# A change to a kernel

A Trainium2 kernel in raw Bass. Each change is traced through the code before it is run; then its result is given, and at the end why.

## The inputs

From the reference program:

~~~python
D_MODEL = 1024
BATCH = 1
SEQ = 256
DEPTH = 2
CTX_LEN = 256
GRID_W = 64
HEAD_DIM = 64
A_Q_HEADS = 6
A_KV_HEADS = 2
F_GROUPS = 4
F_GROUP_CH = 64
C_Q_HEADS = 6
C_KV_HEADS = 2
WINDOW = 128
Q_BLOCK = 128
ROPE_THETA = 10000.0
AXIS_ROT = HEAD_DIM // 2
D_FF = -(-8 * D_MODEL // (3 * 256)) * 256
NORM_EPS = 1e-6
NEG_INF = -1e30
Q_A_W = A_Q_HEADS * HEAD_DIM
KV_A_W = A_KV_HEADS * HEAD_DIM
F_W = F_GROUPS * F_GROUP_CH
Q_C_W = C_Q_HEADS * HEAD_DIM
KV_C_W = C_KV_HEADS * HEAD_DIM
IN_WIDTH = Q_A_W + 2 * KV_A_W + F_W + Q_C_W + 2 * KV_C_W
MIX_WIDTH = Q_A_W + F_W + Q_C_W
RMS_EPS = 1e-6
N_BRANCH = 3
A_HEADS = 6
A_WIDTH = A_HEADS * HEAD_DIM
A_BLOCK = 256
A_TOPK = 3
A_QCHUNK = 32
B_HEADS = 6
B_WIDTH = B_HEADS * HEAD_DIM
B_KV_DIM = HEAD_DIM
B_TOPK = 256
B_IDX_HEADS = 4
B_IDX_DIM = HEAD_DIM
B_QCHUNK = 128
C_GROUPS = ((128, 1), (512, 4), (2048, 16))
C_SLOTS = 4
C_HEADS = C_SLOTS * len(C_GROUPS)
C_WIDTH = C_SLOTS * HEAD_DIM
C_BLOCK = 128
def setup_inputs(seed=0):
    out = dict(first_inputs(seed))
    for name, value in second_inputs(seed + 1).items():
        if name != "x":
            out[name + "_2"] = value
    return out
def setup_inputs(seed=0):
    import zlib
    import numpy as np
    out = dict(_drawn_inputs(seed))
    spreads = {}
    factors = {'b_ada': 2.869,
     'g_mix': 3.531,
     'q_norm': 8.0,
     'k_norm': 8.0,
     'sink': 8.0,
     'norm_g_2': 3.952,
     'final_norm_g_2': 2.824}
    for name, (base, spread) in spreads.items():
        noise = np.random.default_rng([zlib.crc32(name.encode()), seed]).standard_normal(out[name].shape)
        drawn = base * np.exp(spread * noise) if base else spread * noise
        out[name] = jnp.asarray(drawn.astype(out[name].dtype))
    for name, factor in factors.items():
        out[name] = (out[name] * factor).astype(out[name].dtype)
    return out
~~~

## The kernel

This version passes the check below. Parts that the changes do not touch are left out, as marked.

~~~python
from contextlib import ExitStack
import numpy as np
import concourse.bass as bass
from concourse import mybir
ALU = mybir.AluOpType
ACT = mybir.ActivationFunctionType
AX = mybir.AxisListType
F32 = mybir.dt.float32
F32R = mybir.dt.float32r
P = 128
D = 1024
KC = D // P
HD = 64
SEQ = 256
NT = SEQ // P
DEPTH = 2
# ... lines 17 to 29 left out
class Count:
    def __init__(self):
        self.n = {}
    def next(self, sem, k=1):
        self.n[id(sem)] = self.n.get(id(sem), 0) + k
        return self.n[id(sem)]
    def now(self, sem):
        return self.n.get(id(sem), 0)
FIRST_BLOCKS = [
    dict(pieces=[(0, 512)], kind="qk", norm=True, chunk=0),
    dict(pieces=[(896, 1408)], kind="qk", norm=False, chunk=4),
# ... lines 41 to 46 stand in the diff
    dict(pieces=[(0, 512)], kind="qk", norm=False, chunk=0),
    dict(pieces=[(512, 768), (1536, 1792)], kind="qk", norm=False, chunk=4),
    dict(pieces=[(2756, 3268)], kind="qk", norm=False, chunk=13),
    dict(pieces=[(3268, 3780)], kind="qk", norm=False, chunk=17),
    dict(pieces=[(3780, 4292)], kind="qk", norm=False, chunk=21),
    dict(pieces=[(4292, 4676)], kind="v", off=452),
    dict(pieces=[(4676, 5060)], kind="v", off=836),
# ... lines 54 to 70 left out
def ada_plan():
    rounds, unit, ops, kept = [], 0, 0, 0
    for r, blocks in enumerate(ADA_ROUNDS):
        found = []
# ... lines 75 to 85 left out
def proj_jobs(blocks, tiles, kv_tiles=()):
    out = []
    for b, blk in enumerate(blocks):
        w = width(blk["pieces"])
        for t in list(tiles) + list(kv_tiles):
            lo = 384 if t in kv_tiles and blk["kind"] == "qk" else 0
            out.append((b, t, lo, w))
    return out
BESIDE_AT = [[0, 2, 4, 6, 8, 9, 11, 12, 14, 15, 17, 18, 20, 21, 27, 31, 35, 39, 43, 46, 49, 52],
# ... lines 95 to 100 left out
def build_program(nc, a, consts, out):
    ctx = ExitStack()
    with ctx:
# ... lines 104 to 110 left out
        def within(name, of, at, shape, dt=F32):
            return nc.alloc_sbuf_tensor_at(name, shape, dt, offset=where[of] + at)
        def sem(name):
            return ctx.enter_context(nc.semaphore(name))
        where = {}
        resid = sb("resid", [P, 2 * NT, D])
        scr = sb("scr", [P, 2 * NT, D])
        hTh = sb("hTh", [P, KC, 4 * P], F32R)
        hTl = sb("hTl", [P, KC, 4 * P], F32R)
# ... lines 120 to 122 left out
        qkT = sb("qkT", [P, 25 * SEQ])
# ... lines 124 to 128 left out
        rope1 = sb("rope1", [P, NT, 128])
# ... lines 130 to 142 left out
        qkg = sb("qkg", [P, 2, DEPTH, HD])
# ... lines 144 to 151 left out
        hrs = sb("hrs", [P, 2, 8])
# ... lines 153 to 158 left out
        rs = within("rs", "scr", 0, [P, 2, 512])
        rcos = within("rcos", "scr", 4096, [P, 2, 512])
# ... lines 161 to 166 stand in the diff
        ffh = within("ffh", "work", 0, [P, 2, 2, 512], F32R)
        ffl = within("ffl", "work", 8192, [P, 2, 2, 512], F32R)
# ... lines 169 to 195 left out
        ps = [psum[:, i, :] for i in range(8)]
        PJ, SC, TP = (0, 1, 2), (3, 4), (5, 6)
        TURN, OUT, BESIDE = (4, 5), 6, 7
        DOWN_LAST = (4, 5, 6, 7, 0, 1, 2, 3)
        WIDE = (4, 0, 1, 2, 3)
# ... lines 201 to 247 left out
        def splits_beside(step, l, second=None):
# ... lines 249 to 298 left out
        group_done = sem("group_done")
        evac_act = sem("evac_act")
        evac_dve = sem("evac_dve")
        sq_ready = sem("sq_ready")
        hms_ready = sem("hms_ready")
        hrs_ready = sem("hrs_ready")
        hnormed = sem("hnormed")
        rcos_ready = sem("rcos_ready")
        roped_ready = sem("roped_ready")
        tp_done = sem("tp_done")
        tp_evac = sem("tp_evac")
# ... lines 310 to 316 left out
        turned = sem("turned")
# ... lines 318 to 348 left out
        X, C = (0, 1), (2, 3)
        program = [("ada", 0), ("norm1", 0), ("proj1", 0), ("att1", 0), ("wout1", 0), ("norm1b", 0), ("ffn", 0),
                   ("norm1", 1), ("proj1", 1), ("att1", 1), ("wout1", 1), ("norm1b", 1), ("ffn", 1)]
        for l in range(DEPTH):
            program += [("norm2", l), ("proj2", l), ("gates2", l), ("att2", l), ("merge2", l), ("wout2", l)]
# ... lines 354 to 361 stand in the diff
        def kT1(j, base, lo, hi):
            return qkT[:, 0:8 * 512].rearrange("p (c n) -> p c n", n=512)[base:base + HD, j, lo:hi]
        def T2(j, base, lo, hi):
            return qkT[:, :].rearrange("p (c n) -> p c n", n=SEQ)[base:base + HD, j, lo:hi]
        v1 = vals[:, 0:4 * 512].rearrange("p (t n) -> p t n", t=4)
        v2 = vals[:, 0:2 * 1220].rearrange("p (t n) -> p t n", t=2)
        def pairs_first(l):
            found = []
# ... lines 370 to 386 left out
        def pairs_second():
            found, last = [], []
# ... lines 389 to 412 left out
        for step, l in program:
# ... lines 414 to 470 left out
        def plan_wide(w, pieces, n_groups):
            plan(wide_loads(w, pieces, len(units), 0), half_used, plan_count.next(half_used), 4 * width(pieces))
            plan(wide_loads(w, pieces, len(units), 1), group_done, plan_count.next(group_done, n_groups),
                 4 * width(pieces))
# ... lines 475 to 483 left out
        for step, l in program:
            if step in ("ada", "att1"):
                for n, (la, b) in enumerate(ADA_HEAD if step == "ada" else ADA_BESIDE[l]):
# ... lines 487 to 489 left out
                    if step == "ada" and n in (1, 3):
                        pieces = FIRST_BLOCKS[0]["pieces"]
                        done = (half_used, 1) if n == 1 else (group_done, len(tiles_of(l)))
                        plan(wide_loads(a["w_in"][l], pieces, len(units), n // 3), done[0],
# ... lines 494 to 504 stand in the diff
                    behind_ada[len(units)] = plan_count.now(ada_half)
# ... lines 506 to 528 left out
            if step == "ffn":
                nt = len(tiles_of(l))
                ffn_first[l] = (len(units), plan_count.now(gu_done), plan_count.now(down_done))
                order = [("g", 0), ("u", 0)]
# ... lines 533 to 558 left out
        block = ctx.enter_context(nc.Block())
# ... lines 560 to 668 left out
        def _(pe):
# ... lines 670 to 753 left out
                turn_rows("norm1", 0, 0, tiles=(0,))
# ... lines 755 to 759 left out
                turn_rows("norm1", 0, 0, (0, 1), tiles=(1,))
                ada_spread(*made[1])
                turn_rows("norm1", 0, 0, (2, 3), tiles=(1,))
            def start_between():
                made = []
                def sums(n, at):
                    unit[0] = FIRST_UNITS[0] + 1 + 2 * (n - 2)
                    made.append(ada_sums(*ADA_HEAD[n], at))
                def in_front_of_context():
                    ada_spread(*made.pop(0))
                    turn_rows("norm1", 0, 1, (0, 1), by_tile=False)
                    sums(3, 2)
                return {(0, 1): lambda: sums(2, 1), (0, 2): in_front_of_context,
                        (0, 3): lambda: ada_spread(*made.pop(0), 5),
                        (1, 1): lambda: turn_rows("norm1", 0, 1, (2, 3), by_tile=False)}
# ... lines 775 to 784 left out
            def turn_rows(step, l, s, pairs=range(KC // 2), tiles=(0, 1), by_tile=True):
                order = [(n, kk) for n in tiles for kk in pairs]
                if not by_tile:
                    order = [(n, kk) for kk in pairs for n in tiles]
                for n, kk in order:
                    pe.wait_ge(diag_ready, diag0[0] + 2 * s + n + 1)
                    b = norm_banks(step, l, s)[kk]
                    o = bank(b) if n == 0 else ps[b]
                    for x, k in enumerate(bank_rows(step, l)[kk]):
                        mm = pe.matmul(o[:, SEQ * x + P * n:SEQ * x + P * n + P],
                                       resid[:, 2 * s + n, P * k:P * k + P], diag[:, 2 * s + n, :],
                                       start=True, stop=True, skip_group_check=True)
                    if n == 1:
                        mm.then_inc(xnT_done, 1)
                        freed[b] = (hT_ready, row0[0] + rows_place(step, l, s, bank_rows(step, l)[kk][1]))
            def norm(streams, step, l):
# ... lines 801 to 803 left out
            def narrow(u, k0, k1, rhs, free, at=None, halves=(0, 1)):
# ... lines 805 to 811 left out
                                     (hi[:, k, P * f:P * f + P], lo[:, k, P * f:P * f + P]), rhs(k),
                                     k == k0, k == k1 - 1)
# ... lines 814 to 820 stand in the diff
                        in_front[hf, n]()
                    if hf == arrived:
                        have_parts(us[hf])
                        arrived += 1
                    hi, lo = parts(split_of[us[hf]], w)
                    lhs, c0, c1 = groups[n]
                    if hf == 0:
                        banks.append(ring[pj[0] % len(ring)])
                        pj[0] += 1
                        bank(banks[n])
                    for k in range(4):
# ... lines 832 to 843 stand in the diff
                            between()
            def rows_at(step, l, s, k):
                pe.wait_ge(hT_ready, row0[0] + rows_place(step, l, s, k))
            def turn(n_chunks, source, free=tp_evac):
                b = TP[tpn[0] % 2]
                tpn[0] += 1
                o = bank(b)
                for n in range(n_chunks):
                    mm = pe.transpose(o[:, P * n:P * n + P], source(n), ident[:, :])
# ... lines 853 to 864 stand in the diff
                def turn_roped(leave=0):
                    while len(ready) > leave:
                        v, slot, lo, chunks = ready.pop(0)
                        pe.wait_ge(roped_ready, v)
                        for c0 in range(0, chunks, 4):
                            turn(min(4, chunks - c0), lambda n: roped[:, slot, lo + P * (c0 + n):lo + P * (c0 + n) + P])
                def between_halves(b):
                    if blocks is SECOND_BLOCKS:
                        turn_roped(1 if b == 1 else 0)
                    elif b == 2:
                        turn_roped(2)
                    if blocks is SECOND_BLOCKS and b in AGAIN:
                        turn_normed(AGAIN[b])
                    if blocks is SECOND_BLOCKS and b - 1 in INDEX_AT:
                        index_scores(*INDEX_AT[b - 1])
                def turns_in_front(b):
                    if blocks is SECOND_BLOCKS:
                        return {}
                    if b == 1:
                        return {(1, 1): lambda: turn_roped(3), (1, 2): lambda: turn_roped(2)}
                    return {(0, 1): lambda: turn_roped(4), (1, 2): turn_roped}
# ... lines 886 to 899 stand in the diff
                            n_roped[0] += 1
                            ready.append((n_roped[0], nq % 2, lo, 5 if blk.get("dup") else (hi - lo) // P))
# ... lines 902 to 909 stand in the diff
                    nk = u["nk"]
                    o = u["logits"]
# ... lines 912 to 923 left out
                def turn_probs(u):
                    pe.wait_ge(prob_ready, 2 * u["step"] + 2)
                    for n in range(u["turns"]):
                        at = TURN[(u["turn0"] + n) % 2]
                        o = bank(at)
                        chunks = min(4, 2 * u["w"] // P - 4 * n)
# ... lines 930 to 932 left out
                        mm.then_inc(turned, 1)
# ... lines 934 to 948 left out
                for i in range(len(steps) + lag + 1):
                    if i < len(steps):
                        logits(steps[i])
# ... lines 952 to 957 stand in the diff
                        values(steps[i - lag - 1])
                    next(beside, None)
# ... lines 960 to 1107 left out
            def index_scores(t, h0):
                pe.wait_ge(tp_evac, index_turns[0])
# ... lines 1110 to 1121 left out
            for step, l in program:
                if step == "ada":
                    start_up()
                if step in ("norm1", "norm1b") and (step, l) != ("norm1", 0):
                    if (step, l) != ("norm1b", 0):
                        norm({"norm1": 2, "norm1b": 1}[step], step, l)
# ... lines 1128 to 1143 stand in the diff
                    pj[0] = 0
                    pe.wait_ge(hT_ready, row0[0] + 12)
                    for _ in GATE_UNITS:
                        gate_groups()
                if step == "att2":
                    if l == 0:
                        pe.wait_ge(masks2_rounded, 1)
                    pe.wait_ge(tp_evac, c.now(tp_evac))
                    attention(att[step, l], True, merge_gates(), ready2[0])
                if step == "wout1":
                    pe.wait_ge(mix_split, pairs_until("att1", l) - 3)
                    pe.wait_ge(mixT_ready, c.now(mixT_ready) - 1)
                    def last_mixed():
                        pe.wait_ge(mix_split, pairs_until("att1", l))
                        pe.wait_ge(mixT_ready, c.now(mixT_ready))
# ... lines 1159 to 1179 left out
        def _(act):
# ... lines 1181 to 1197 left out
            def split_ahead(ahead=SPLIT):
                while n_split[0] < min(n_used[0] + ahead, barriers[passed[0]]):
                    w = n_split[0]
                    u, m, _, _ = splits[w]
                    act.wait_ge(*loaded(u))
                    if w >= SPLIT:
                        act.wait_ge(*splits[w - SPLIT][2:])
                    act.activation(wh[:, w % SPLIT, 0:m], raw[:, u % RING, 0:m], ACT.Copy).then_inc(hi_ready, 1)
                    n_split[0] += 1
            def evac_group(dst, src, fn=ACT.Copy, ring=PJ, scale=1.0):
# ... lines 1208 to 1210 left out
                act.activation(dst, ps[b][:, src[0]:src[1]], fn, scale=scale).then_inc(evac_act, 1)
            def evac_turn(dst, n_chunks):
                act.wait_ge(tp_done, c.next(tp_done))
                b = TP[tpn[0] % 2]
                tpn[0] += 1
                act.activation(dst, ps[b][:, 0:P * n_chunks].rearrange("p (c n) -> p c n", n=P), ACT.Copy)\
                    .then_inc(tp_evac, 1)
            def proj(blocks, jobs, first, l=0):
                pj[0] = 0
                ring = WIDE if first else PJ
                def root(t):
                    return 1.0 if first else rstd[:, t if l else 2 + t:t + 1 if l else 3 + t]
                ready, fresh = [], []
                nq = 0
                def keep_roped(entry):
                    chunk, t, lo, chunks = entry
                    n = 4 * P if first else SEQ
                    view = qkT[:, 0:(8 if first else 25) * n].rearrange("p (c n) -> p c n", n=n)
# ... lines 1229 to 1232 left out
                for b, blk in enumerate(blocks):
# ... lines 1234 to 1238 left out
                    if not first and b == 1:
                        keep_roped(ready.pop(0))
# ... lines 1241 to 1248 stand in the diff
                            n_used[0] += 1
                            split_ahead()
                        if blk["kind"] == "qk":
                            n_qk[0] += 1
                            if nq >= 2:
                                act.wait_ge(roped_ready, n_qk[0] - 2)
                            if blk["norm"]:
                                act.wait_ge(group_done, c.now(group_done) + 1)
                                act.activation(rcos[:, nq % 2, lo:hi], ps[ring[pj[0] % len(ring)]][:, 0:hi - lo],
                                               ACT.Square).then_inc(sq_ready, 1)
# ... lines 1259 to 1271 left out
                    if (b, l, first) == (6, 0, False):
                        act.wait_ge(masks_loaded, 16)
                        act.activation(masks2r[:, :, :, :], masks2, ACT.Copy).then_inc(masks2_rounded, 1)
# ... lines 1275 to 1280 left out
                    ready, fresh = fresh, []
                    while len(ready) > (2 if len(mine) == 4 or b == 0 else 0):
                        keep_roped(ready.pop(0))
# ... lines 1284 to 1289 stand in the diff
                    nonlocal gate
                    act.wait_ge(group_done, c.next(group_done))
                    act.activation(mgate[gate], ps[BESIDE], ACT.Copy).then_inc(evac_act, 1)
                    gate += 1
                    n_used[0] += 1
                def probs(i):
                    u, s = steps[i], i % 4
                    act.wait_ge(shift_ready, u["step"] + 1)
                    if i >= u["score_after"]:
                        act.wait_ge(turned, steps[i - u["score_after"]]["turn1"])
# ... lines 1300 to 1305 left out
                def keep_turned(j):
# ... lines 1307 to 1310 left out
                    for n in range(u["turns"]):
                        m = min(512, 2 * u["w"] - 512 * n)
                        act.wait_ge(turned, u["turn0"] + n + 1)
# ... lines 1314 to 1376 left out
            def norm(streams, which, l, step):
# ... lines 1378 to 1430 left out
                    return
                for s in range(streams):
# ... lines 1433 to 1438 stand in the diff
                    if step == "norm1" and s == 0:
                        split_ahead(2)
# ... lines 1441 to 1452 left out
            def norm2(l):
# ... lines 1454 to 1526 left out
            for step, l in program:
# ... lines 1528 to 1533 left out
                if step == "final":
                    norm_rows(0, step, l)
                    act.wait_ge(last_gained, 1)
# ... lines 1537 to 1544 stand in the diff
                    attention(att[step, l], splits_beside(step, l), False,
                              BESIDE_AT[l][ada_slots(l):])
                if step in ("wout1", "wout2"):
                    tiles = tiles_of(l) if step == "wout1" else X
# ... lines 1549 to 1556 left out
                if step == "gates2":
                    pj[0] = 0
                    for k in range(4):
                        evac_group(gsil[:, 2 * k:2 * k + 2, :].rearrange("p c n -> p (c n)"), (0, 512), ACT.Silu,
                                   ring=WIDE)
# ... lines 1562 to 1582 left out
        def _(dve):
            c = Count()
            pj, scn = [0], [0]
            def link(ins):
                ins.then_inc(dve_chain, 1)
                dve.wait_ge(dve_chain, c.next(dve_chain))
            def own(ins, s):
                ins.then_inc(s, 1)
                dve.wait_ge(s, c.next(s))
            n_split, n_used, passed = [0], [0], [1]
            def split_ahead(ahead=SPLIT):
                while n_split[0] < min(n_used[0] + ahead, barriers[passed[0]]):
                    rest(splits[n_split[0]][0], 0)
                    n_split[0] += 1
# ... lines 1597 to 1671 left out
            def norm(streams, which, l, step):
# ... lines 1673 to 1685 left out
                def rows(s, pairs):
                    at = slice(SEQ * s, SEQ * s + SEQ)
                    for kk in pairs:
                        hi = hTh[:, 2 * kk:2 * kk + 2, at]
                        if kk in from_act(step, l, s):
                            slot = value_slot(kk)
                            c.next(hTh_ready, 2)
                            dve.wait_ge(hval_ready, c.next(hval_ready, 2))
                        else:
                            slot = hval[:, 0, :]
                            dve.wait_ge(hTh_ready, c.next(hTh_ready, 2))
                            p_ = ps[norm_banks(step, l, s)[kk]]
                            for x in range(2):
                                k = 2 * kk + x
                                dve.tensor_scalar(slot[:, SEQ * x:SEQ * x + SEQ], p_[:, SEQ * x:SEQ * x + SEQ],
                                                  scl[:, l, which, k, s:s + 1], mod[:, l, 3 * which, k, s:s + 1],
                                                  ALU.mult, ALU.add).then_inc(dve_chain, 1)
                            dve.wait_ge(dve_chain, c.next(dve_chain, 2))
                        own(dve.tensor_tensor(hTl[:, 2 * kk:2 * kk + 2, at], slot.rearrange("p (k n) -> p k n", k=2),
                                              hi.bitcast(F32), ALU.subtract), hT_ready)
# ... lines 1706 to 1718 left out
                for s in range(streams):
                    if (step, l) == ("norm1b", 1):
                        make_diag(s, (1,))
# ... lines 1722 to 1727 stand in the diff
                    if step == "norm1" and s == 0:
                        split_ahead(2)
# ... lines 1730 to 1733 left out
            def low_pairs(pairs, banks, at, scale):
                for kk in pairs:
                    dve.wait_ge(hTh_ready, c.next(hTh_ready, 2))
                    for x in range(2):
                        k = 2 * kk + x
                        ins = dve.scalar_tensor_tensor(
# ... lines 1740 to 1744 left out
            def norm2(l):
                banks = norm_banks("norm2", l, 0)
# ... lines 1747 to 1770 left out
            def head_squares(n, lo, hi):
                h = (hi - lo) // HD
                dve.wait_ge(sq_ready, c.next(sq_ready))
                link(dve.tensor_reduce(hss[:, n % 2, 0:h], rcos[:, n % 2, lo:hi].rearrange("p (h d) -> p h d", d=HD),
                                       AX.X, ALU.add))
                own(dve.tensor_scalar(hss[:, n % 2, 0:h], hss[:, n % 2, 0:h], 1.0 / HD, EPS, ALU.mult, ALU.add),
                    hms_ready)
            def proj(blocks, jobs, first, l):
                nq = 0
                n_normed = sum(blocks[b].get("norm", False) for b, _, _, _ in jobs)
                for b, t, lo, hi in jobs:
                    blk = blocks[b]
                    c.next(evac_act)
# ... lines 1784 to 1791 stand in the diff
                        if t == 1 and not first:
                            n_used[0] += 1
# ... lines 1794 to 1801 left out
                    nh = (hi - lo) // HD
                    dve.wait_ge(evac_act, c.now(evac_act))
                    if blk["norm"]:
# ... lines 1805 to 1808 left out
                        dve.wait_ge(hrs_ready, c.next(hrs_ready))
# ... lines 1810 to 1818 left out
                    if nq >= 2:
                        dve.wait_ge(tp_done, tp_of[s])
                    roped_in = t in X
                    if roped_in:
                        table = (rope1 if first else rope2)[:, t, 64:128]
# ... lines 1824 to 1843 left out
                    for n, (s0, s1, dst, pat) in enumerate(segs):
                        def view(x):
                            return x.rearrange(pat["pattern"], v=2, g=3) if pat else x
                        if roped_in:
                            ins = dve.tensor_tensor(dst, view(rcos[:, s, s0:s1]), view(rsin[:, s0:s1]), ALU.add)
# ... lines 1849 to 1857 left out
                    if t == 1 and not first:
# ... lines 1859 to 1861 left out
                        if b in INDEX_AT:
                            if b == 3:
                                link(dve.tensor_scalar(iw16[:, :, :], v2[:, :, SV_IW:SV_IW + 4], IDX_SCALE, None,
                                                       ALU.mult))
# ... lines 1866 to 1871 stand in the diff
                scn[0] += 1
                return ps[b]
            def attention(steps, second, splits_at, beside=None):
                def shifts(i):
# ... lines 1876 to 1882 left out
                    if u["sink"] is None:
                        dve.tensor_scalar(shift[:, s, :], smax[:, s, :], -SCALE, None, ALU.mult).then_inc(shift_ready, 1)
# ... lines 1885 to 1890 left out
                def shares(i):
# ... lines 1892 to 1897 left out
                    for x in range(2):
                        p = u["score"][:, x * u["w"]:x * u["w"] + u["w"]]
                        dve.tensor_scalar(p, p, share[:, s, x:x + 1], None, ALU.mult).then_inc(prob_ready, 1)
# ... lines 1901 to 2185 left out
            for step, l in program:
# ... lines 2187 to 2195 left out
                if step == "norm1b":
                    norm(len(tiles_of(l)) // 2, 1, l, step)
                if step == "norm2":
# ... lines 2199 to 2207 stand in the diff
                    proj(SECOND_BLOCKS, jobs2, False, l)
                    c.next(group_done, len(jobs2))
# ... lines 2210 to 2233 left out
        def _(pool):
# ... lines 2235 to 2287 left out
            def head_roots(n, h):
                pool.wait_ge(hms_ready, c.next(hms_ready))
                pool.tensor_tensor(hrs[:, n % 2, 0:h], hss[:, n % 2, 0:h], mhalf[:, 0:h], ALU.pow)\
                    .then_inc(hrs_ready, 1)
            def proj(blocks, jobs, first):
                nq = 0
                n_normed = sum(blocks[b].get("norm", False) for b, _, _, _ in jobs)
                for b, t, lo, hi in jobs:
                    blk = blocks[b]
# ... lines 2297 to 2301 left out
                    nh = (hi - lo) // HD
# ... lines 2303 to 2307 left out
                    if t in X:
                        if blk["norm"]:
                            pool.wait_ge(hnormed, c.next(hnormed))
                        else:
                            pool.wait_ge(evac_act, c.now(evac_act))
                            if nq >= 2:
                                pool.wait_ge(roped_ready, nr[0] - 1)
                        table = (rope1 if first else rope2)[:, t, 0:64]
                        v = src.rearrange("p (h d) -> p h d", d=HD)
                        w = rcos[:, s, lo:hi].rearrange("p (h d) -> p h d", d=HD)
                        pool.tensor_tensor(w, v, table.unsqueeze(1).broadcast_to([P, nh, HD]), ALU.mult)\
                            .then_inc(rcos_ready, 1)
                        c.next(rcos_ready)
                    elif blk["norm"]:
                        c.next(hnormed)
                    nq += 1
# ... lines 2324 to 2329 stand in the diff
                    rows[0] += 16 if by_chunk(step, l) else 8
                    if l == 0:
# ... lines 2332 to 2335 left out
                if step == "norm1b":
                    inv_sqrt(step, l)
                    rows[0] += 2 * len(tiles_of(l))
                    pool.wait_ge(hT_ready, rows[0])
                    pool.memset(scr[:, 0:len(tiles_of(l)), :], 0.0).then_inc(yzero, 1)
                if step == "norm2" and l == 0:
# ... lines 2342 to 2349 stand in the diff
                            hi, lo = mixT(u["chunk"], u["tok"], u["tok"] + SEQ, False)
                            pool.wait_ge(mix_lead, u["pair"] + 1)
# ... lines 2352 to 2359 left out
                if step == "merge2":
                    for p in range(4):
                        pool.wait_ge(evac_dve, c.next(evac_dve, 3) - 1)
                        x, y = branch[:, p % 2, 0, :], branch[:, p % 2, 1, :]
                        pool.tensor_tensor(x, x, y, ALU.add).then_inc(branch_sum, 1)
# ... lines 2365 to 2408 left out
def kernel(**inputs):
# ... lines 2410 to 2413 left out
    arrays, args, consts = {}, {}, {}
# ... lines 2415 to 2417 left out
        args[name] = nc.dram_tensor(f"in_{name}", arr.shape, _mybir.dt.from_np(arr.dtype), kind="ExternalInput").ap()
    for name, arr in tables().items():
        arrays[f"const_{name}"] = arr
        consts[name] = nc.dram_tensor(f"const_{name}", arr.shape, F32, kind="ExternalInput").ap()
# ... lines 2422 to 2425 left out
~~~

## The check

Each version is built for the chip and then run in the instruction-level simulator with its race detector on. The run must end, and the outputs must be finite and agree with the reference within bounds. A version can fail by a data race, a semaphore race, a deadlock, NaN or inf, wrong values, a read of memory that it has not written, or a refusal by the build. The simulator fills memory that was never written with NaN and refuses most reads of bytes that still belong to an earlier tile. The race detector takes semaphore waits and drains, with what follows from them, as order. Queue order serves between TensorE's matmuls and transposes, except in the row-tile case below; on another engine it does not order a compute instruction's write after an earlier compute instruction's read, whatever the distance. It also counts as data races, when nothing orders them, two engines on one PSUM bank and 32-partition quadrant, reads included; two matmuls from different row tiles of one tiling mode into one bank and quadrant; and two Pool instructions in which different Q7 cores both read or both write the same 16 partitions, the cores being counted from each operand's start partition. A wait on an engine's compute instruction covers its earlier compute instructions. Most reads of SBUF or PSUM bytes last written under another tensor's name are refused, padding included.

## Change 1, to the kernel above

~~~diff
--- before.py
+++ after.py
@@ -41,6 +41,7 @@
     dict(pieces=[(512, 896), (1408, 1536)], kind="v", off=0),
 ]
 FV_A, FV_F, FV_C = 0, 128, 384
+CONTEXT_KV = [(384, 640), (1280, 1536)]
 SECOND_BLOCKS = [
     dict(pieces=[(1792, 1984), (2432, 2752)], kind="qk", norm=False, chunk=8, dup=True),
     dict(pieces=[(768, 1152), (1984, 2048), (2752, 2756)], kind="v", off=0),
@@ -161,6 +162,7 @@
         rsin = within("rsin", "scr", 8192, [P, 512])
         roped = within("roped", "scr", 10240, [P, 2, 640])
         four = within("four", "scr", 4096, [P, 1, 512])
+        kctx = within("kctx", "scr", 15360, [P, NT, P])
         adar = within("adar", "scr", 8192, [P, 2, 512])
         mixv = within("mixv", "scr", 0, [P, 2, SEQ])
         mixo = within("mixo", "qkT", 4 * 18 * SEQ, [P, 2, SEQ])
@@ -354,8 +356,7 @@
         program += [("final", 1)]
         def tiles_of(l):
             return X + C if l == 0 else X
-        def jobs1(l):
-            return proj_jobs(FIRST_BLOCKS, tiles_of(l), () if l == 0 else C)
+        jobs1 = proj_jobs(FIRST_BLOCKS, X + C)
         jobs2 = proj_jobs(SECOND_BLOCKS, X)
         def qT1(j, base, t):
             return qkT[:, 0:8 * 512].rearrange("p (c n) -> p c n", n=512)[base:base + HD, j, t * P:(t + 1) * P]
@@ -494,11 +495,14 @@
                              plan_count.next(*done), 4 * width(pieces))
                 barriers.append(len(splits))
             if step in ("proj1", "proj2"):
-                blocks, jobs = (FIRST_BLOCKS, jobs1(l)) if step == "proj1" else (SECOND_BLOCKS, jobs2)
                 w = a["w_in"][l] if step == "proj1" else a["w_in_2"][l]
-                for b, blk in enumerate(blocks):
-                    if (step, l, b) != ("proj1", 0, 0):
-                        plan_wide(w, blk["pieces"], sum(j[0] == b for j in jobs))
+                found = [blk["pieces"] for blk in (FIRST_BLOCKS if step == "proj1" else SECOND_BLOCKS)]
+                if step == "proj1" and l == 0:
+                    found = found[1:]
+                elif step == "proj1":
+                    found.insert(1, CONTEXT_KV)
+                for pieces in found:
+                    plan_wide(w, pieces, len(tiles_of(l) if step == "proj1" else X))
             if step in ("wout1", "wout2"):
                 tiles = tiles_of(l) if step == "wout1" else X
                 if step == "wout1":
@@ -814,7 +818,7 @@
                 if halves[-1] == 1:
                     mm.then_inc(group_done, 1)
                     freed[b] = (free, c.next(free))
-            def wide(us, groups, w, free, between=None, ring=WIDE, order=None, in_front={}, fresh=None):
+            def wide(us, groups, w, free, between=None, ring=WIDE, order=None, in_front={}, fresh=None, free_at=None):
                 banks, arrived = [], 0
                 for hf, n in order or [(hf, n) for hf in range(2) for n in range(len(groups))]:
                     if (hf, n) in in_front:
@@ -832,12 +836,13 @@
                         if (hf, n, k) in in_front:
                             in_front[hf, n, k]()
                         if fresh and n % 2 == 0:
-                            rows_at(*fresh, n // 2, 4 * hf + k)
+                            step, l, s0 = fresh
+                            rows_at(step, l, s0 + n // 2, 4 * hf + k)
                         mm = product(ps[banks[n]][:, 0:c1 - c0], lhs(4 * hf + k), (hi[:, k, c0:c1], lo[:, k, c0:c1]),
                                      hf == 0 and k == 0, hf == 1 and k == 3)
                     if hf == 1:
                         mm.then_inc(group_done, 1)
-                        freed[banks[n]] = (free, c.next(free))
+                        freed[banks[n]] = (free, free_at[n] if free_at else c.next(free))
                     if (hf, n) == (0, len(groups) - 1):
                         mm.then_inc(half_used, 1)
                         if between:
@@ -853,12 +858,7 @@
                 mm.then_inc(tp_done, 1)
                 freed[b] = (free, c.next(free))
             def proj(blocks, jobs, ring, fresh):
-                order, in_front = None, {}
-                if fresh == ("norm1", 0):
-                    in_front = start_between()
-                if fresh == ("norm1", 1):
-                    order = [(0, 0), (0, 1), (1, 0), (0, 2), (0, 3), (1, 1), (1, 2), (1, 3)]
-                    in_front = {(0, 2): lambda: turn_rows("norm1", 1, 1, by_tile=False)}
+                in_front = start_between() if blocks is FIRST_BLOCKS else {}
                 pj[0] = 0
                 ready = []
                 nq = 0
@@ -886,14 +886,13 @@
                 at = SEQ if blocks is SECOND_BLOCKS else 0
                 for b, blk in enumerate(blocks):
                     mine = [j for j in jobs if j[0] == b]
-                    first = fresh == ("norm1", 0) and b == 0
+                    first = blocks is FIRST_BLOCKS and b == 0
                     wide(FIRST_UNITS if first else (unit[0], unit[0] + 1),
                          [(lambda n, at=at + P * t: (hTh[:, n, at:at + P], hTl[:, n, at:at + P]), lo, hi)
                           for _, t, lo, hi in mine], width(blk["pieces"]), evac_act,
-                         lambda b=b: between_halves(b), ring, *((order, in_front, fresh) if b == 0 else
-                                                                (None, turns_in_front(b))))
-                    if fresh != ("norm1", 1) or b != 1:
-                        turn_roped()
+                         lambda b=b: between_halves(b), ring, None, *((in_front, fresh) if b == 0 else
+                                                                      (turns_in_front(b),)))
+                    turn_roped()
                     unit[0] = FIRST_UNITS[1] + 1 if first else unit[0] + 2
                     if blk["kind"] == "qk":
                         for _, t, lo, hi in mine:
@@ -902,8 +901,35 @@
                             nq += 1
                 turn_roped()
             n_roped = [0]
+            def proj_last(l):
+                first, at = n_roped[0], c.now(evac_act)
+                freed_at = dict(x=(at + 1, at + 2), kv=(at + 7, at + 8), c=(at + 9, at + 10), v=(at + 11, at + 12))
+                pj[0] = 0
+                def turn_roped(n, lo=0):
+                    pe.wait_ge(roped_ready, first + n + 1)
+                    turn((512 - lo) // P, lambda x: roped[:, n % 2, lo + P * x:lo + P * x + P])
+                def turn_context(n):
+                    pe.wait_ge(evac_act, at + 3 + 2 * n)
+                    turn(1, lambda x: kctx[:, n, :])
+                def both(f, *args):
+                    f(*args[0])
+                    f(*args[1])
+                def block(tiles, name, in_front, fresh=None):
+                    wide((unit[0], unit[0] + 1),
+                         [(lambda n, t=t: (hTh[:, n, P * t:P * t + P], hTl[:, n, P * t:P * t + P]), 0, 512)
+                          for t in tiles], 512, evac_act, in_front=in_front, fresh=fresh, free_at=freed_at[name])
+                    unit[0] += 2
+                block(X, "x", {(1, 1): lambda: turn_rows("norm1", l, 1, by_tile=False)}, ("norm1", l, 0))
+                block(C, "kv", {}, ("norm1", l, 1))
+                block(X, "c", {(0, 1): lambda: both(turn_context, (0,), (1,)), (1, 0): lambda: turn_roped(0),
+                               (1, 1): lambda: turn_roped(1)})
+                block(X, "v", {(0, 1): lambda: both(turn_roped, (2, 384), (3, 384)), (1, 1): lambda: turn_roped(4)})
+                turn_roped(5)
+                n_roped[0] += 6
+                c.next(evac_act, 12)
             def attention(steps, second, beside, vals_ready):
                 lag = TURN_LAG[second]
+                all_turned = c.now(tp_evac)
                 def logits(u):
                     for b in u["banks"]:
                         bank(b)
@@ -952,6 +978,8 @@
                     if 0 <= i - lag < len(steps):
                         turn_probs(steps[i - lag])
                     next(beside, None)
+                    if not second and i == 1:
+                        pe.wait_ge(tp_evac, all_turned)
                     if i == lag + 1:
                         pe.wait_ge(evac_act, vals_ready)
                     if 0 <= i - lag - 1 < len(steps):
@@ -1128,16 +1156,18 @@
                         turn_rows(step, l, 0, by_tile=step == "norm1b")
                 if step == "norm2":
                     turn_sums(l)
-                if step == "proj1":
-                    proj(FIRST_BLOCKS, jobs1(l), WIDE, ("norm1", l))
+                if step == "proj1" and l == 0:
+                    proj(FIRST_BLOCKS, jobs1, WIDE, ("norm1", l, 0))
+                if step == "proj1" and l:
+                    proj_last(l)
                 if step == "proj2":
                     scn[0] = 0
                     index_turns[0] = c.now(tp_evac) + 4
-                    proj(SECOND_BLOCKS, jobs2, PJ, ("norm2", l))
+                    proj(SECOND_BLOCKS, jobs2, PJ, ("norm2", l, 0))
                 if step == "att1":
                     if l == 0:
                         pe.wait_ge(consts_loaded, 16 * N_LATER)
-                    pe.wait_ge(tp_evac, c.now(tp_evac))
+                    pe.wait_ge(tp_evac, c.now(tp_evac) - 1)
                     attention(att[step, l], False, placed(beside_first(l), l), c.now(evac_act))
                 if step == "gates2":
                     ready2[0] = c.now(evac_act)
@@ -1241,8 +1271,6 @@
                     for n, (_, t, lo, hi) in enumerate(mine):
                         if not first and b == 0:
                             act.wait_ge(rstd_ready, c.next(rstd_ready))
-                        if first and l and (b, n) == (0, 3):
-                            split_ahead(3)
                         if n == 2:
                             while ready:
                                 keep_roped(ready.pop(0))
@@ -1284,6 +1312,52 @@
                 while ready:
                     keep_roped(ready.pop(0))
             n_qk = [0]
+            def proj_last(l):
+                done, q0, chunks = c.now(group_done), n_qk[0], qkT[:, 0:8 * 512].rearrange("p (c n) -> p c n", n=4 * P)
+                def group(n):
+                    act.wait_ge(group_done, done + n + 1)
+                    return ps[WIDE[n % len(WIDE)]]
+                def next_split():
+                    n_used[0] += 1
+                    split_ahead()
+                def rows(n, nq, lo, norm):
+                    if nq >= 2:
+                        act.wait_ge(roped_ready, q0 + nq - 1)
+                    o = group(n)[:, 0:512 - lo]
+                    if norm:
+                        act.activation(rcos[:, nq % 2, lo:512], o, ACT.Square).then_inc(sq_ready, 1)
+                    act.activation(rs[:, nq % 2, lo:512], o, ACT.Copy).then_inc(evac_act, 1)
+                def keep(chunk, t, n=1):
+                    evac_turn(chunks[:, chunk:chunk + n, P * t:P * t + P], n)
+                next_split()
+                rows(0, 0, 0, True)
+                rows(1, 1, 0, True)
+                next_split()
+                for n in range(2):
+                    o = group(2 + n).rearrange("p (c x n) -> p c x n", c=2, x=2)
+                    act.activation(kctx[:, n, :], o[:, 1, 0, :], ACT.Copy).then_inc(evac_act, 1)
+                    v = v1[:, 2 + n, :].rearrange("p (c n) -> p c n", n=P)[:, 0:4:3, :]
+                    act.activation(v, o[:, :, 1, :], ACT.Copy).then_inc(evac_act, 1)
+                next_split()
+                rows(2, 2, 384, True)
+                keep(7, 2)
+                keep(7, 3)
+                next_split()
+                keep(0, 0, 4)
+                rows(3, 3, 384, True)
+                keep(0, 1, 4)
+                next_split()
+                rows(4, 4, 0, False)
+                rows(5, 5, 0, False)
+                keep(3, 2)
+                keep(3, 3)
+                for n in range(2):
+                    act.activation(v1[:, n, :], group(6 + n), ACT.Copy).then_inc(evac_act, 1)
+                    keep(4, n, 4)
+                n_used[0] += 2
+                n_qk[0] += 6
+                c.next(group_done, 8)
+                c.next(evac_act, 12)
             def attention(steps, splits_at, second, four_at=()):
                 gate = 0
                 def keep_gate():
@@ -1433,6 +1507,9 @@
                     split_ahead(1 + s)
                     norm_rows(s, step, l)
                     split_ahead(1 + s)
+                    if s and step == "norm1":
+                        n_used[0] += 1
+                        split_ahead()
                     if s == 0:
                         act.wait_ge(mod_ready, 2 * l + which + 2)
                     lead_rows(s, (0, 1))
@@ -1537,8 +1614,10 @@
                     act.wait_ge(rstd_ready, c.now(rstd_ready))
                     act.activation(xn2[:, 1, 0:512], xn2[:, 1, 0:512], ACT.Copy, scale=rstd[:, 1:2])\
                         .then_inc(last_scaled, 1)
-                if step == "proj1":
-                    proj(FIRST_BLOCKS, jobs1(l), True, l)
+                if step == "proj1" and l == 0:
+                    proj(FIRST_BLOCKS, jobs1, True, l)
+                if step == "proj1" and l:
+                    proj_last(l)
                 if step == "proj2":
                     proj(SECOND_BLOCKS, jobs2, False, l)
                 if step == "att1":
@@ -1722,6 +1801,9 @@
                     split_ahead(1)
                     if step == "norm1" or s:
                         make_diag(s)
+                    if step == "norm1" and s:
+                        n_used[0] += 1
+                        split_ahead()
                     if step == "norm1" and s == 0:
                         in_norm.pop()()
                     rows(s, (0, 1))
@@ -1784,8 +1866,6 @@
                     if t == 0 or (t == 1 and (first or b == 0)):
                         n_used[0] += 1
                         split_ahead()
-                    if first and l and (b, t) == (0, 2):
-                        split_ahead(3)
                     if t == 0 and not first and b in AGAIN:
                         low_normed(l, AGAIN[b])
                     if blk["kind"] != "qk":
@@ -1866,6 +1946,74 @@
                             index_part(*INDEX_AT[b])
             tps = [0]
             tp_of = [0, 0]
+            def proj_last(l):
+                at = c.now(evac_act)
+                tps[0] += 2
+                def next_split():
+                    n_used[0] += 1
+                    split_ahead()
+                def heads(x):
+                    return x.rearrange("p (h d) -> p h d", d=HD)
+                def scaled(n, lo):
+                    dve.wait_ge(hrs_ready, c.next(hrs_ready))
+                    nh = (512 - lo) // HD
+                    v = heads(rs[:, n % 2, lo:512])
+                    link(dve.tensor_tensor(v, v, hrs[:, n % 2, 0:nh].unsqueeze(2).broadcast_to([P, nh, HD]), ALU.mult))
+                    if lo == 0:
+                        q = heads(rs[:, n % 2, 0:384])
+                        link(dve.tensor_tensor(q, q, qkg[:, 0, l, :].unsqueeze(1).broadcast_to([P, 6, HD]), ALU.mult))
+                    k = heads(rs[:, n % 2, 384:512])
+                    own(dve.tensor_tensor(k, k, qkg[:, 1, l, :].unsqueeze(1).broadcast_to([P, 2, HD]), ALU.mult),
+                        hnormed)
+                def rotated(n, t):
+                    if n >= 2:
+                        dve.wait_ge(tp_done, tp_of[n % 2])
+                    table = rope1[:, t, 64:128]
+                    v, w, r = heads(rs[:, n % 2, :]), heads(rsin[:, :]), roped[:, n % 2, :]
+                    link(dve.tensor_tensor(w[:, :, 0:32], v[:, :, 32:64],
+                                           table[:, 0:32].unsqueeze(1).broadcast_to([P, 8, 32]), ALU.mult))
+                    link(dve.tensor_tensor(w[:, :, 32:64], v[:, :, 0:32],
+                                           table[:, 32:64].unsqueeze(1).broadcast_to([P, 8, 32]), ALU.mult))
+                    dve.wait_ge(rcos_ready, c.next(rcos_ready))
+                    def view(x):
+                        return x.rearrange("p (v g d) -> p v g d", v=2, g=3)
+                    link(dve.tensor_tensor(r[:, 0:384].rearrange("p (g v d) -> p v g d", g=3, v=2),
+                                           view(rcos[:, n % 2, 0:384]), view(rsin[:, 0:384]), ALU.add))
+                    own(dve.tensor_tensor(r[:, 384:512], rcos[:, n % 2, 384:512], rsin[:, 384:512], ALU.add),
+                        roped_ready)
+                    turned(n)
+                def copied(n):
+                    dve.wait_ge(tp_done, tp_of[n % 2])
+                    own(dve.tensor_copy(roped[:, n % 2, 384:512], rs[:, n % 2, 384:512]), roped_ready)
+                    turned(n)
+                def turned(n):
+                    tps[0] += 1
+                    tp_of[n % 2] = tps[0]
+                next_split()
+                head_squares(0, 0, 512)
+                head_squares(1, 0, 512)
+                next_split()
+                dve.wait_ge(evac_act, at + 1)
+                scaled(0, 0)
+                rotated(0, 0)
+                next_split()
+                dve.wait_ge(evac_act, at + 2)
+                scaled(1, 0)
+                rotated(1, 1)
+                next_split()
+                head_squares(2, 384, 512)
+                head_squares(3, 384, 512)
+                for n in (2, 3):
+                    dve.wait_ge(evac_act, at + 5 + n)
+                    scaled(n, 384)
+                    copied(n)
+                next_split()
+                for t in X:
+                    dve.wait_ge(evac_act, at + 9 + t)
+                    rotated(4 + t, t)
+                n_used[0] += 2
+                c.next(evac_act, 12)
+                c.next(group_done, 8)
             def score_bank(ring=SC):
                 dve.wait_ge(score_done, c.next(score_done))
                 b = ring[scn[0] % len(ring)]
@@ -2199,9 +2347,11 @@
                     if l == 0:
                         dve.wait_ge(gains_loaded, 32)
                     norm2(l)
-                if step == "proj1":
-                    proj(FIRST_BLOCKS, jobs1(l), True, l)
-                    c.next(group_done, len(jobs1(l)))
+                if step == "proj1" and l == 0:
+                    proj(FIRST_BLOCKS, jobs1, True, l)
+                    c.next(group_done, len(jobs1))
+                if step == "proj1" and l:
+                    proj_last(l)
                 if step == "proj2":
                     scn[0] = 0
                     picks = index_picks()
@@ -2324,6 +2474,27 @@
                     nr[0] += 1
             nr = [0]
             rows = [0]
+            def proj_last():
+                at = c.now(evac_act)
+                def cosines(n, t):
+                    v, w = (x[:, n % 2, :].rearrange("p (h d) -> p h d", d=HD) for x in (rs, rcos))
+                    pool.tensor_tensor(w, v, rope1[:, t, 0:64].unsqueeze(1).broadcast_to([P, 8, HD]), ALU.mult)\
+                        .then_inc(rcos_ready, 1)
+                normed = c.next(hnormed, 4) - 4
+                head_roots(0, 8)
+                head_roots(1, 8)
+                for n in range(2):
+                    pool.wait_ge(hnormed, normed + n + 1)
+                    cosines(n, n)
+                head_roots(2, 2)
+                head_roots(3, 2)
+                for t in X:
+                    pool.wait_ge(evac_act, at + 9 + t)
+                    pool.wait_ge(roped_ready, nr[0] + 3 + t)
+                    cosines(4 + t, t)
+                nr[0] += 6
+                c.next(rcos_ready, 4)
+                c.next(evac_act, 12)
             for step, l in program:
                 if step == "norm1":
                     inv_sqrt(step, l)
@@ -2342,8 +2513,10 @@
                     both_roots()
                 elif step in ("norm2", "final"):
                     inv_sqrt(step, l)
-                if step == "proj1":
-                    proj(FIRST_BLOCKS, jobs1(l), True)
+                if step == "proj1" and l == 0:
+                    proj(FIRST_BLOCKS, jobs1, True)
+                if step == "proj1" and l:
+                    proj_last()
                 if step == "att1":
                     for u in att[step, l]:
                         if u["n"] == 1:
~~~

### Trace

1. Hunks in order.
- `CONTEXT_KV`: a 512-column weight piece list.
- `kctx`: a view of `scr` at byte 15360, [P, 2, 128].
- `jobs1` becomes one list, used for layer 0 only.
- Plan: layer 1 gets four wide pairs of units, two groups each.
- `wide`: `free_at`, and a third element in `fresh`.
- PE `proj`: the layer 1 branches go.
- PE `proj_last`; `all_turned` in `attention`.
- PE dispatch: `tp_evac` minus 1 before att1.
- ACT: a `split_ahead(3)` goes, `proj_last` comes, and one split is added in `norm`.
- DVE: the same, with its own `proj_last`.
- Pool: `proj_last` and its dispatch.

2. Space and alias of `kctx`. `roped` is 10240 + 2·640·4 = 15360, and `kctx` is 15360 + 1024 = 16384, which is exactly the end of `scr` (4·1024·4). It overlaps no printed view other than `scr` itself. ACT writes it after group 2 or 3, which needs the hT rows of stream 1 and hence the end of the earlier residual work. PE reads it under the same name after `evac_act`. The operands are legal: SBUF in, TP bank out.

3. Columns. `CONTEXT_KV` gives [kA 384:512, vA 512:640, kC 1280:1408, vC 1408:1536]. ACT views `(c x n)`: `o[:, 1, 0, :]` is kC, `o[:, :, 1, :]` is vA and vC, stored in 128-column blocks 0 and 3, matching FV_A = 0 and FV_C = 384. `rows(2, 2, 384, True)` takes bank columns 0:128, kA, into rs 384:512. The FV_F columns of context tiles are not rewritten. Does anything read them in layer 1? `tiles_of(1)` is X, so no context output is made; the mixing code itself is left out.

4. `evac_act` numbers. ACT order: rows0 = 1, rows1 = 2, kctx0 = 3, v = 4, kctx1 = 5, v = 6, rows2 = 7, rows3 = 8, rows4 = 9, rows5 = 10, v = 11, 12. `turn_context` waits 3 and 5: right. `freed_at["kv"] = (at + 7, at + 8)` looks late, but banks of groups 2 and 3 are read again by rows2 and rows3, so 7 and 8 are the last reads. All four engines advance by 12.

5. Banks. WIDE = (4,0,1,2,3): groups 0..7 take 4,0,1,2,3,4,0,1. Group 5 waits 1, group 6 waits 2, group 7 waits 7. ACT's `WIDE[n % 5]` agrees. Transposes use 5 and 6, each guarded through `bank()`. No bank conflict results.

6. Transpose order. PE: ctx0, ctx1, roped0, 1, 2, 3, 4, 5. ACT keeps: (7,2), (7,3), (0,0,4), (0,1,4), (3,2), (3,3), (4,0,4), (4,1,4). These match item by item. DVE's `tps[0] += 2` skips the context pair, so roped0 is the third; `copied(2)` waits for 3, `copied(3)` for 4, `rotated(4)` for 5, `rotated(5)` for 6. Each is the turn that read the slot being overwritten.

7. Shared slots. Could ACT's rows2 overwrite rs or rcos slot 0 in use? It waits `roped_ready` q0+1, after `rotated(0)`, whose `rcos_ready` wait also covers Pool's read of rs. rows3 waits q0+2, rows4 q0+3, rows5 q0+4: the slot's previous user each time. Pool's `cosines(4)` waits evac 9 and `nr + 3`, after `copied(2)`, and `head_squares(2)` precedes that. `hrs` slot 0 is rewritten only after `hms_ready` of squares 2, which DVE issues after `scaled(0)`, completed through `link`. `hss` slot 0 is rewritten by squares 2 after DVE's `hrs_ready` wait in `scaled(0)`. The DVE read-after-writes, which DRAIN alone does not make safe by the Trainium skill's VectorE page, all go through `link` or `own`.

8. Counts. `hnormed`: 4 by DVE, Pool reserves 4. `rcos_ready`: Pool 4, DVE waits in rotated 0, 1, 4, 5. `sq_ready`, `hms_ready` and `hrs_ready` get 4 each. `roped_ready` rises by 6; `n_roped`, `n_qk` and `nr` rise by 6. `group_done` is 8 in the plan, PE, ACT and DVE.

9. Split progress. Units u0..u7; `n_used` gains 1 in norm, 5 in `next_split`, 2 at the end: 8 on both engines. The split permitted at gain g waits for unit g−1's use, whatever SPLIT is. In norm s=1 the wait is for u0, freed by x half 0, which needs only stream 0 rows, already issued by DVE. ACT #1 waits for x done, needing `turn_rows` of stream 1: DVE's `make_diag(s)` stands before its added split, so the diagonal exists. #2 waits for kv half, #3 kv done, #4 c half, after ACT has already queued keep(7,2) and keep(7,3). #5 waits for c done, which needs roped0 and roped1.

10. Does DVE close a cycle in step 9? DVE #4, after `rotated(1)`, needs ACT #4, which needs only c half 0 and the context turns. DVE #5, after `copied(3)`, needs ACT #5, which follows rows3 and keep(0,1,4); these depend on roped1. `copied(3)` needs evac 8 and the fourth turn, both before ACT #5. No cycle.

11. The tail. PE v block (0,1) turns roped2 and 3; the banks were released by keep(0,0,4) and keep(0,1,4). (1,1) turns roped4, needing rows4, after ACT #5. ACT's group 6 is done at (1,0), before that turn, and keep(4,0,4) follows. The last turn precedes keep(4,1,4). It ends.

12. `turn_rows` for stream 1. Its old place was in front of (0,2), after (1,0) with groups 0 and 1 open; the new one is in front of (1,1), again after (1,0) with banks 4 and 0 open. Groups 2 and 3 then take their banks through `bank()`. `rows_at` with s0 = 1 waits for stream 1 in kv; tile 1 of a pair follows tile 0's wait.

13. The shared norm hunks test `step == "norm1"` without l. Does layer 0 take an extra `n_used`? In ACT a `return` stands just before the stream loop, and PE's dispatch excludes ("norm1", 0) from its call of `norm`; DVE's corresponding lines are left out. Nothing printed shows layer 0's norm1 in that loop.

14. Att1's relaxed wait. Only the last evacuation is left outstanding: chunks 4..7 of tile 1 (layer 1) or tile 3 (layer 0). `pe.wait_ge(tp_evac, all_turned)` follows logits of steps 0 and 1. Are those two reading chunks 0..3 only? The step order in `pairs_first` is left out; if branch A leads, as chunk numbering suggests, they do. The wait stands before logits(2). The bank being evacuated is still guarded by `freed`.

15. `wide` now assigns local `step, l, s0`; no other printed line in it uses those names. The positional call gives order None, then `in_front` and `fresh`: correct. `v1[...][:, 0:4:3, :]` has two blocks, equal in shape to the source.

16. Weighing: counts, slots, banks and split waits close with no fault. The riskiest new access is the first two logits of att1 beside the last evacuation of `qkT`, closed by `all_turned` if those steps belong to the first branch. Lesser doubts are the left-out norm guard of DVE and the stale FV_F columns. A pass is forecast.

Verdict before the run: it passes the check (chance of passing: 77 in 100).

### Result

The version passed the check. It also gave the right result on a Trainium2 chip.

## Why change 1 passed

A near version deadlocked:

~~~text
DeadlockException: Deadlock detected!
simulate(): machine quiescent with 44 timeline(s) still parked — deadlock:
  core 0 I-10903: parked on SemWait { wait: SyncWait { sync_type: semaphore, id: 149, ant_name: Some("group_done"), wait_mode: sem_ge_imm, wait_value: Some(36), wait_reg: None }, receive_overhead_ns: 8 }
  core 0 I-14062: parked on SemWait { wait: SyncWait { sync_type: semaphore, id: 141, ant_name: Some("hi_ready"), wait_mode: sem_ge_imm, wait_value: Some(92), wait_reg: None }, receive_overhead_ns: 7 }
[cut]
~~~

From that version to this one:

~~~diff
--- before.py
+++ after.py
@@ -503,5 +503,5 @@
                     found.insert(1, CONTEXT_KV)
                 for pieces in found:
-                    plan_wide(w, pieces, len(tiles_of(l)))
+                    plan_wide(w, pieces, len(tiles_of(l) if step == "proj1" else X))
             if step in ("wout1", "wout2"):
                 tiles = tiles_of(l) if step == "wout1" else X
~~~

The change replaces a count taken from the job list, `sum(j[0] == b for j in jobs)`, with a formula. That count becomes the `group_done` value that frees the second unit of a pair, through `plan_count.next(group_done, n_groups)`. The rule comes from the code: the planned increment must equal the groups PE issues per block.

For proj1 it is `len(tiles_of(l))`: 4 at layer 0, 2 at layer 1, as `jobs1` and `proj_last` issue. proj2 always runs `jobs2 = proj_jobs(SECOND_BLOCKS, X)`, two groups per block. `len(tiles_of(l) if step == "proj1" else X)` keeps 2 there.

The near version used `len(tiles_of(l))` for both. At layer 0 proj2 therefore planned 4 groups per block while PE made 2, so the target ran ahead by 2 more with each block. A split waiting to reuse a unit's slot then asks for groups that PE can make only with weights not yet split. The message shows both halves: a wait on `group_done` for 36 and a wait on `hi_ready` for 92. It names no engine or line, and the left-out plan lines prevent rebuilding 36, so placing it in layer 0's proj2 is likely rather than shown. The one differing line fixes the cause.

The trace in hindsight. The forecast was right. Steps 4 to 11 decided it for `proj_last`; their counts hold on recount. The near version's risk was missed: step 8's "`group_done` is 8 in the plan" covers layer 1's proj1 only, and no step counts proj2 at layer 0, where the new formula needs `else X`.

Step 12, "with groups 0 and 1 open", is false: after (1,0) group 0 has had its last matmul and its `group_done` increment, so only group 1, in bank 0, is still accumulating. Step 10's "needs only c half 0 and the context turns" leaves out that ACT #4 also follows `rows(2, 2, 384, True)`, which waits for the `roped_ready` of `rotated(0)`; DVE issues `rotated(0)` before its own #4, so the conclusion stands.

Steps 13 and 14 rested on left-out lines (DVE's guard, `pairs_first`), and step 3 left open the FV_F columns of the context tiles, which layer 1 does not rewrite. The pass and the right chip result show no failure from these doubts, though the simulator alone settles nothing about the chip.

To carry over. When a planned semaphore target changes from counting a job list to a formula over tiles, recount it for every step and layer that calls the planner, here proj2 at layer 0 as well as the rewritten proj1.
